# A change to a kernel

A Trainium2 kernel in raw Bass. Each change is traced through the code before it is run; then its result is given, and at the end why.

## The inputs

From the reference program:

~~~python
D_MODEL = 2048
BATCH = 1
SEQ = 256
DEPTH = 1
N_MIXERS = 2
N_HEADS = 16
HEAD_DIM = 128
N_KV_GROUPS = 4
HEADS_PER_GROUP = N_HEADS // N_KV_GROUPS
CMP_BLOCK = 32
CMP_STRIDE = 16
CMP_HIDDEN = 2 * HEAD_DIM
SEL_BLOCK = 64
SEL_TOPK = 16
WINDOW = 512
Q_BLOCK = 128
N_GATES = 3
KV_WIDTH = N_KV_GROUPS * HEAD_DIM
NSA_IN_COLS = N_HEADS * HEAD_DIM + 6 * KV_WIDTH + N_GATES * N_HEADS
REL_BUCKETS = 32
REL_MAX_DIST = 128
SSM_GROUP = 16
SSM_GROUPS = D_MODEL // SSM_GROUP
SSM_STATE = 64
D_FF = ((8 * D_MODEL + 2) // 3 + 255) // 256 * 256
N_NSA_LAYERS = (DEPTH + N_MIXERS - 1) // N_MIXERS
N_S5_LAYERS = DEPTH // N_MIXERS
RMS_EPS = 1e-6
NEG_INF = -1e30
FORCE_SCORE = 1e9
CHUNK = 64
MLSTM_HEADS = 8
MLSTM_WIDTH = D_MODEL
MLSTM_HEAD_DIM = MLSTM_WIDTH // MLSTM_HEADS
QK_CONV_WIDTH = 4
POOL_GROUPS = 4
POOL_WIDTH = D_MODEL // 2
POOL_GROUP_DIM = POOL_WIDTH // POOL_GROUPS
POOL_WINDOWS = (2, 4, 8, 16)
_drawn_inputs = setup_inputs
def setup_inputs(seed=0):
    out = dict(first_inputs(seed))
    for name, value in second_inputs(seed + 1).items():
        if name != "x":
            out[name + "_2"] = value
    return out
def setup_inputs(seed=0):
    import zlib
    import numpy as np
    out = dict(_drawn_inputs(seed))
    spreads = {}
    factors = {'mix_norm_g': 3.259,
     'cmp_pos_k': 7.917,
     'mlstm_i_bias_2': 64.0,
     'qk_conv_b_2': 8.0,
     'mlstm_norm_w_2': 3.088,
     'ffn_norm_g': 4.253,
     'cmp_pos_v': 2.715}
    for name, (base, spread) in spreads.items():
        noise = np.random.default_rng([zlib.crc32(name.encode()), seed]).standard_normal(out[name].shape)
        drawn = base * np.exp(spread * noise) if base else spread * noise
        out[name] = jnp.asarray(drawn.astype(out[name].dtype))
    for name, factor in factors.items():
        out[name] = (out[name] * factor).astype(out[name].dtype)
    return out
~~~

## The kernel

This version passes the check below. Parts that the changes do not touch are left out, as marked.

~~~python
import math
from contextlib import ExitStack, contextmanager
import numpy as np
import concourse.bass as bass
from concourse import mybir
F32 = mybir.dt.float32
F32R = mybir.dt.float32r
ACT = mybir.ActivationFunctionType
ALU = mybir.AluOpType
P = 128
S = 256
D = 2048
TT = S // P
KT = D // P
# ... lines 15 to 27 left out
BLK, FT = 512, 4
HB, HT = BLK // 2, FT // 2
CC = 1024
NB = KT // 2
ND = FKT // 2
RING = 4
AHEAD = 3
NUP = FF // BLK
# ... lines 36 to 43 left out
C_DOWN = C_UP + 2 * NUP * NB
C_ML = C_DOWN + 4 * ND
C_MG = C_ML + 1 + 4 * NML
C_WO = C_MG + 4 * NMG
CHUNKS = C_WO + 4 * NB
NARROW = (C_G1, C_ML + NB)
B_KV, B_G1, B_VC, B_Q = 0, 8, 9, 13
B_OUT = B_Q + 2 * GROUPS
B_UP = B_OUT + 4
B_DOWN = B_UP + 2 * NUP
B_ML = B_DOWN + 4
# ... lines 55 to 69 left out
MIX, FFN, FINAL, PRE = range(4)
# ... lines 71 to 97 left out
        self.engine, self.done, self.start, self.k, self.i, self.per = engine, done, 0, 0, 0, 0
# ... lines 99 to 112 left out
def program(nc, d):
# ... lines 114 to 120 left out
    x_hl = sb("x_hl", [P, KT, 2, S], F32R)
    h = sb("h", [P, KT, S])
# ... lines 123 to 125 left out
    gains = sb("gains", [P, 4, KT])
    gain2 = sb("gain2", [P, KT])
    stat = sb("stat", [P, 2, S])
    with ExitStack() as early:
        sq = sb("sq", [P, FT, S], scope=early)
# ... lines 131 to 170 left out
    with ExitStack() as s2:
# ... lines 172 to 177 left out
        down_turn = sb("down_turn", [P, FT, S], scope=s2)
        f_squares = f_a[:, :, :].rearrange("p t c -> p (t c)").rearrange("p (f s) -> p f s", f=FT)
    with ExitStack() as s3:
        ya_lead = sb("ya_lead", [P, 32], scope=s3)
        ya_hl = sb("ya_hl", [P, KT, 2, S], F32R, scope=s3)
        yb_hl = sb("yb_hl", [P, 2 * len(POOLS), 2, S], F32R, scope=s3)
        with ExitStack() as s3a:
# ... lines 185 to 187 left out
            head_gain = sb("head_gain", [P, KT], scope=s3a)
# ... lines 189 to 201 left out
            g_bias = sb("g_bias", [P, 2 * MH], scope=s3a)
            g_t = sb("g_t", [P, 3, TT, MH], scope=s3a)
            g_max = sb("g_max", [P, MH, TT], scope=s3a)
            dec = sq[:, 0:3, :].rearrange("p a b -> p (a b)").rearrange("p (n c) -> p n c", n=2)
# ... lines 206 to 208 left out
        with ExitStack() as s3b:
            m_hl = sb("m_hl", [P, KT, 2, S], F32R, scope=s3b)
# ... lines 211 to 226 left out
    m_01 = ctx.enter_context(nc.psum_tensor("misc01", [P, 2 * BLK], F32))
# ... lines 228 to 232 left out
    chunks_done = sem("chunks_done")
    taken = sem("taken")
# ... lines 235 to 240 left out
    xh_ready, x_ready = sem("xh_ready"), sem("x_ready")
    sq_ready, stats_ready, stats_sum = sem("sq_ready"), sem("stats_ready"), sem("stats_sum")
# ... lines 243 to 253 left out
    cur_in, cur_free, decay_in = sem("cur_in"), sem("cur_free"), sem("decay_in")
# ... lines 255 to 264 left out
    mn_var, mn_root, o_sig, zg_sig = sem("mn_var"), sem("mn_root"), sem("o_sig"), sem("zg_sig")
# ... lines 266 to 271 left out
    rows_in, hf_done = sem("rows_in"), sem("hf_done")
# ... lines 273 to 275 left out
    x_sq = [sq[:, :, :], q_t[:, :, :]] + [k_flat[:, n * FT * S:(n + 1) * FT * S].rearrange("p (a s) -> p a s", s=S) for n in range(2)]
# ... lines 277 to 287 left out
    def parts(at, j):
        w, whole = w_hl[at.slot(j)], raw[at.slot(j)][:, :]
        if at.n == 0 and at.at(j) in NARROW:
            both = w[:, :, :].rearrange("p a c -> p (a c)").rearrange("p (k a c) -> p k a c", k=KT, a=2)
            return both[:, :, 0, :], both[:, :, 1, :], whole.rearrange("p (k c) -> p k c", k=KT)
        return w[:, 0, :], w[:, 1, :], whole
    h_rows = h[:, :, :].rearrange("p k s -> p (k s)").rearrange("p (t d) -> p t d", t=TT)
    def row_block(n):
        return h_rows[:, :, n * BLK:(n + 1) * BLK]
    by_features = m_01[:, :].rearrange("p (f s) -> p f s", f=FT)
# ... lines 298 to 306 left out
    def ml_block(i, b):
        if isinstance(i, int) and i == 0 and b == 0:
            return Pos(C_ML), B_ML
        return Pos(C_ML + 1 + b * NB, i, NML), B_ML + 1 + i * ML_PART + ML_UNITS[b]
    def ml_set(i, b):
        return ml_block(i, b)[1] % 2
# ... lines 313 to 343 left out
    def _(pool):
# ... lines 345 to 353 left out
        pool.wait_ge(chunks_done, 2)
        for dst, name in ((w2[:, :, :, :], "w2"), (pos[:, :, :], "pos"), (valid[:, :], "valid")):
            pool.dma_start(dst, d[name]).then_inc(small_in, 16)
        pool.wait_ge(u_ready, 1)
        pool.dma_start(u_dram, u_row[:, :]).then_inc(u_out, 16)
        pool.wait_ge(u_out, 16)
        pool.dma_start(bias[:, :, 0:S], bass.AP(tensor=u_dram.tensor, offset=0,
                                              ap=[[1, P], [2 * S, HEADS], [1, S]])).then_inc(bias_in, 16)
        pool.wait_ge(bias_in, 16)
        near = (S - (CB - 1) - P + CS - 1) // CS
        g.tensor_copy(bias[:, :, S:S + near], bias[:, :, P + CB - 1:S:CS])
        g.memset(bias[:, :, S + near:S + NC], NEG)
        own.link(g.tensor_copy(bias[:, :, S + NC:S + 2 * NC], bias[:, :, CB - 1:S:CS]))
        def load_bias(gi):
            pool.dma_start(bias_g[:, :, :], bias[:, bass.ds(gi * HPG, HPG), :]).then_inc(bg_in, 16)
        def group(gi, first=False, last_group=False):
            for n in range(HPG):
                if n == 1:
                    if not first:
                        pool.wait_ge(o_done, gi * HPG)
                    for b in range(2):
                        g.tensor_copy(v_g[:, b, :, :], v_sw[:, b, :, bass.ds(gi * DH, DH)])
                    g.tensor_copy(v_cg[:, :], v_c[:, gi, :]).then_inc(vg_ready, 1)
                if n == HPG - 1 and not last_group:
                    pool.wait_ge(masked, gi * HPG + HPG)
                    load_bias(gi + 1)
                pool.wait_ge(share_ready, gi * HPG + (n + 1))
                pr, sh = prob[n % 2], share[n % 2]
                for b, t, lo, w in ((1, 0, O_SEL, P), (1, 1, O_SEL + P, S), (2, 0, O_WIN, P), (2, 1, O_WIN + P, S)):
                    last = g.tensor_tensor(pr[:, lo:lo + w], pr[:, lo:lo + w],
                                           sh[:, b, t:t + 1].to_broadcast([P, w]), ALU.mult)
                last.then_inc(probs_ready, 1)
        pool.wait_ge(taken, B_Q)
        pool.wait_ge(x_ready, KT)
        pool.wait_ge(sq_ready, 4)
        pool.dma_start(h_rows, d["x_rows"]).then_inc(rows_in, 16)
        pool.wait_ge(kvc_ready, 1)
        load_bias(0)
        g.memset(prob_ct[:, :].bitcast(F32), 0.0)
        group(0, first=True)
# ... lines 394 to 400 stand in the diff
        pool.wait_ge(g_row_ready, 1)
        pool.dma_start(g_dram, g_row).then_inc(g_out, 16)
        pool.wait_ge(g_out, 16)
        pool.dma_start(decay[:, :, P:TRI], bass.AP(tensor=g_dram.tensor, offset=0,
                                                 ap=[[0, P], [S, MH], [1, S]])).then_inc(g_bc_in, 16)
        pool.wait_ge(decay_ready, MH // 2)
        g.tensor_copy(dec[:, :, :], decay[:, 0:2, :]).then_inc(dec_ready, 1)
        with pool.Fori(1, 4) as i:
            pool.wait_ge(cur_free, i)
            g.tensor_copy(dec[:, :, :], decay[:, bass.ds(i * 2, 2), :]).then_inc(dec_ready, 1)
            pool.dma_start(cur[:, :], d["cur"][i]).then_inc(cur_in, 16)
        pool.wait_ge(chunks_done, C_WO)
        for dst, name in ((gain_row, "final"), (post_row, "post")):
            pool.dma_start(dst[:, :], bass.AP(tensor=d[name].tensor, offset=0, ap=[[0, P], [1, D]])).then_inc(post_in, 16)
        for n, (t, q) in enumerate(((0, 2), (0, 3), (1, 2))):
            pool.wait_ge(y_scaled, n + 1)
            g.tensor_tensor(piece(y_t, t, q), piece(y_t, t, q), piece(h_rows, t, q), ALU.add).then_inc(y2_ready, 1)
    @block.scalar
    def _(act):
        own = Chain(act, act_own)
        a = nc.scalar.activation
        def split(at, j):
            if not at.exists(j):
                return
            act.wait_ge(raw_ready[at.slot(j)], (at.lap(j) + 1) * 16)
            if at.after_first_lap(j):
                act.wait_ge(chunks_done, at.at(j) - (RING - 1))
            high, _, whole = parts(at, j)
            a(high, whole, ACT.Copy).then_inc(hi_ready, 1)
        def take_cross(done, unit, src, dst):
            act.wait_ge(chunks_done, done)
            if not isinstance(unit, int) or unit > 0:
                act.wait_ge(taken, unit)
            a(dst, src, ACT.Copy).then_inc(crossed, 1)
        def splits(at, count, extras=None, unit=None, the_set=0):
            for j in range(count):
                split(at, j + AHEAD)
                if unit is not None and j == count // 2:
                    take_cross(at.at(j), unit, sums(the_set)[1], cross[:, :, :])
                if extras and j in extras:
                    extras[j]()
            if unit is not None:
                take_cross(at.at(count), unit + 1, sums(the_set + 1)[1], cross[:, :, :])
        def operand(kt, n, src=None):
            gain = gain2[:, kt] if n is None else gains[:, n, kt]
            a(x_hl[:, kt, 0, :], h[:, kt, :] if src is None else src, ACT.Copy, scale=gain).then_inc(xh_ready, 1)
        def block_operand(n, gain, count, src=turn):
            act.wait_ge(hf_done, count)
            for f in range(FT):
                operand(bass.ds(n * FT + f, 1), gain, src[:, f:f + 1, :])
        def root(n, count, cols=slice(0, S + TT)):
            act.wait_ge(var_ready, count)
            a(rms[:, n, cols], rtmp[:, cols], ACT.Sqrt).then_inc(rms_ready, 1)
        def square(dst, src, free, scale=1.0):
            if free is not None:
                act.wait_ge(stats_ready, free)
            return a(dst, src, ACT.Square, scale=scale)
        act.dma_start(gains[:, :, :], d["gains"]).then_inc(gains_in, 16)
# ... lines 459 to 477 left out
        def square_x(n):
            square(x_sq[n], h[:, 4 * n:4 * n + 4, :], None).then_inc(sq_ready, 1)
# ... lines 480 to 483 left out
        splits(Pos(C_KV + NB), NB, {3: lambda: root(MIX, 1)}, B_KV + 2)
# ... lines 485 to 527 left out
                if real(gi, n - 1) and not late:
                    exps(gi, n - 1)
            elif last_head(gi, n - 2):
                take_pt(gi, n - 2)
        def attentions(gi, slots=NB):
            return {s: lambda s=s: attention(gi, s) for s in range(slots)}
        splits(Pos(C_Q), NB, {0: lambda: hidden_gelu(1)}, B_Q, B_Q)
        splits(Pos(C_Q + NB), NB, attentions(0), B_Q + 2, B_Q)
        with act.Fori(1, GROUPS - 1) as gi:
            splits(Pos(C_Q + NB, gi, NB), NB, attentions(gi), gi * 2 + (B_Q + 2), B_Q)
        def out_operand(n):
            block_operand(n, FFN, n + 1)
        def row_squares(n):
            act.wait_ge(taken, B_OUT + n + 1)
            if n == 0:
                act.wait_ge(stats_sum, 1)
            else:
                act.wait_ge(rows_squared, n)
            for t, spare in enumerate((stat, cross)):
                last = a(flat(spare[:, :, :]), row_block(n)[:, t, :], ACT.Square, accum_out=ffn_sq[:, t, n:n + 1])
            last.then_inc(rows_squared, 1)
        splits(Pos(C_OUT), 2 * NB, attentions(3, ATT_SLOTS + 1))
        splits(Pos(C_OUT + 2 * NB), NB, {0: lambda: row_squares(0), 2: lambda: out_operand(0), 4: lambda: row_squares(1),
                                         6: lambda: out_operand(1)})
        splits(Pos(C_OUT + 3 * NB), NB, {2: lambda: row_squares(2), 4: lambda: out_operand(2)})
        def up_high(i):
            act.wait_ge(ft_done, i + 1)
            a(f_hl[:, bass.ds(i * FT, FT), 0, :], turn[:, :, :], ACT.Copy).then_inc(fh_ready, 1)
        def up(i, first):
            at = Pos(C_UP, i, 2 * NB)
            splits(at, NB, {2: lambda: row_squares(3), 3: lambda: out_operand(3), 6: lambda: root(FFN, 2, slice(S, S + TT))} if first else
                   {4: lambda: up_high(i - 1)})
            act.wait_ge(chunks_done, at.at(NB))
            act.wait_ge(taken, i * 2 + B_UP)
            if first:
                act.wait_ge(rms_ready, 2)
            for t in range(TT):
                last = a(f_a[:, t, :], up_set(0)[:, t, :], ACT.Sigmoid, scale=col(FFN, t))
            last.then_inc(up_sig, 1)
            splits(Pos(C_UP + NB, i, 2 * NB), NB)
# ... lines 568 to 585 stand in the diff
                   {4: lambda n=n: down_operand(n - 1), 6: lambda n=n: down_squares(n - 1)})
        def token_sigmoid(i, b, dst, done):
            for t in range(TT):
                last = a(dst[:, t, :], by_tokens(i, b)[:, t, :], ACT.Sigmoid, scale=col(PRE, t))
            last.then_inc(done, 1)
        def zg_sigmoid(i):
            at = ml_block(i, 5)[0]
            act.wait_ge(chunks_done, at.at(NB))
            token_sigmoid(i, 5, z_gate, zg_sig)
        def ya_high(i):
            act.wait_ge(yat_done, i + 1)
            for f in range(FT):
                kt = i * FT + f
# ... lines 599 to 605 stand in the diff
                act.wait_ge(first_normed, 1)
            else:
                act.wait_ge(taken, ml_block(i, 0)[1] + 2)
            a(t2[:, 0:2, :], t1[:, 2:4, :], ACT.Sigmoid).then_inc(z_sig, 1)
            if first:
                splits(Pos(C_ML + NB), 1)
                take_cross(C_ML + NB + 1, B_ML + 2, sets[(B_ML + 2) % 2][LOW:LOW + 2 * MH, 0:S], cross[0:2 * MH, 0, :])
            def softplus():
                act.wait_ge(g2_pre, 1)
                own.link(a(g_t[:, 1, :, :], g_t[:, 0, :, :], ACT.Exp))
                a(g_t[:, 1, :, :], g_t[:, 1, :, :], ACT.Ln, bias=1.0).then_inc(g2_log, 1)
            def yb_high():
                act.wait_ge(yb_made, i + 1)
                a(yb_hl[:, bass.ds(i * 2, 2), 0, :], t2[:, 2:4, :], ACT.Copy).then_inc(ybh_ready, 1)
            def conv_sigmoid(n):
                act.wait_ge(conv_ready, i * 2 + (n + 1))
                a(t2[:, :, :], t1[:, :, :], ACT.Sigmoid).then_inc(conv_sig, 1)
            def decays(pair):
                act.wait_ge(decay_arg, 1)
                for k in (2 * pair, 2 * pair + 1):
                    for t in range(TT):
                        part = decay[:, k, t * P:(t + 1) * P + t * P]
                        last = a(part, part, ACT.Exp, bias=g_max[:, k, t:t + 1])
                if pair == MH // 2 - 1:
                    last = a(emm[:, :, :], emm[:, :, :], ACT.Exp)
                last.then_inc(decay_ready, 1)
            splits(ml_block(i, 1)[0], NB, {5: yb_high, 2: softplus} if first else {6: yb_high},
                   ml_block(i, 1)[1], ml_set(i, 1))
            splits(ml_block(i, 2)[0], NB, {4: lambda: conv_sigmoid(0)}, ml_block(i, 2)[1], ml_set(i, 2))
            decay_steps = {k: lambda k=k: decays(k) for k in range(MH // 2)} if first else {}
            splits(ml_block(i, 3)[0], NB, {4: lambda: conv_sigmoid(1)} | decay_steps)
            def take_pmt(n):
                act.wait_ge(mpt_done, i * 2 + (n + 1))
                a(pm_t[:, :], m[1][:, 0:TRI], ACT.Copy).then_inc(mpt_ready, 1)
            def square_head(n):
                act.wait_ge(mh_done, i * 2 + (n + 1))
                for t in range(TT):
                    last = a(t1[:, t, :], m[2 + n][:, t * MD:(t + 1) * MD], ACT.Square, accum_out=head_sq[:, t, n:n + 1])
                last.then_inc(mh_sq, 1)
            def head_roots():
                act.wait_ge(mn_var, i + 1)
                a(flat(head_sq[:, :, :]), flat(head_sq[:, :, :]), ACT.Sqrt).then_inc(mn_root, 1)
            at = ml_block(i, 4)[0]
            splits(at, NB, {4: lambda: take_pmt(0), 6: lambda: square_head(0)})
            act.wait_ge(chunks_done, at.at(NB))
            token_sigmoid(i, 4, o_gate, o_sig)
            splits(ml_block(i, 5)[0], NB, {0: lambda: take_pmt(1), 2: lambda: square_head(1), 4: head_roots})
# ... lines 653 to 655 left out
        def merge_gate(at, b, dst, done):
            act.wait_ge(chunks_done, at.at(NB))
# ... lines 658 to 680 left out
        def square_out(n, t):
            if n < 3:
                act.wait_ge(chunks_done, C_WO + (n + 1) * NB)
            elif t == 0:
                act.wait_ge(half_out, 1)
            else:
                act.wait_ge(chunks_done, CHUNKS)
            if n > 0:
                act.wait_ge(out_squared, 2 * n + t - 1)
            a(flat(sq[:, 2 * t:2 * t + 2, :]), sets[(B_WO + n) % 2][:, t * BLK:(t + 1) * BLK], ACT.Square,
# ... lines 691 to 714 left out
    def _(dve):
# ... lines 716 to 724 left out
        def splits(at, count, extras=None, urgent=None, half=None):
            for j in range(count):
                if urgent and j in urgent:
                    urgent[j]()
                split(at, j + AHEAD)
                if half and j == count // 2:
                    dve.wait_ge(chunks_done, at.at(count // 2))
                    half()
                if extras and j in extras:
                    extras[j]()
            dve.wait_ge(chunks_done, at.at(count))
        def psum(number):
            return sets[number % 2][:, :].rearrange("p (f s) -> p f s", f=FT)
        def summed(dst, unit, the_set, no_cross):
            dve.wait_ge(crossed, unit + (1 - no_cross))
            return tt(dst, sums(the_set)[0], cross[:, :, :], ALU.add)
        def halves(dst):
            return [dst[:, h * HT:(h + 1) * HT, :] for h in range(2)]
        def operand(kt, n, count, src=None):
            gain = gain2[:, kt] if n is None else gains[:, n, kt]
            dve.wait_ge(xh_ready, count)
            stt(x_hl[:, kt, 1, :], h[:, kt, :] if src is None else src, gain, x_hl[:, kt, 0, :].bitcast(F32),
                ALU.mult, ALU.subtract).then_inc(x_ready, 1)
        def variance(count, bank=0, width=S + TT):
            dve.wait_ge(stats_sum, count)
            own.link(v.tensor_scalar(rtmp[:, 0:width], m[bank][:, 0:width], 1.0 / D, EPS, ALU.mult, ALU.add))
            v.reciprocal(rtmp[:, 0:width], rtmp[:, 0:width]).then_inc(var_ready, 1)
# ... lines 752 to 766 left out
        tt(gain2[:, :], gains[:, FINAL, :], gains[:, PRE, :], ALU.mult)
        def add_x_squares(dst, src, count):
            dve.wait_ge(sq_ready, count)
            own.link(tt(x_sq[dst], x_sq[dst], x_sq[src], ALU.add))
        def add_squares(src, k, count, first):
            dve.wait_ge(sq_ready, count)
# ... lines 773 to 779 left out
        def take(unit, the_set, no_cross, dst, norm, scale=None):
            own.link(summed(dst, unit, the_set, no_cross))
# ... lines 782 to 785 left out
        def take_block(at, unit, the_set, no_cross, dst, norm, scale=None, free=None, **steps):
# ... lines 787 to 791 left out
            splits(at, NB, half=take_low, **steps)
# ... lines 793 to 801 left out
        def first_half():
            dve.wait_ge(u_out, 16)
            summed(kv_c[:, 0, 0:HT, :], B_KV, B_KV, 0).then_inc(taken, 1)
        def all_x_squares():
            add_x_squares(0, 2, 4)
            add_squares(sq, 0, 4, True)
        def low_sums():
            dve.wait_ge(chunks_done, NB - 1)
# ... lines 810 to 816 left out
        summed(kv_c[:, 0, HT:, :], B_KV + 1, B_KV + 1, 0).then_inc(taken, 1)
# ... lines 818 to 821 left out
        splits(Pos(C_KV + NB), NB, {2: lambda: variance(1)}, half=rows_normed)
        take(B_KV + 3, B_KV + 3, 0, high_rows, MIX)
        v.memset(blk_hl[:, :, :, GROUPS * NC:LOW].bitcast(F32), 0.0)
        for n in range(2):
            def blk_input(n=n):
# ... lines 827 to 829 left out
                for half in range(2):
                    src = kv_c[:, n, :, :].rearrange("p g (c l) -> p l g c", l=CS)[:, :, :, half:half + NC]
                    tt(blk_in[:, half * CS:(half + 1) * CS, :, :], src,
                       pos[:, n, half * CS:(half + 1) * CS].unsqueeze(2).unsqueeze(3)
# ... lines 834 to 838 left out
            def take_keys(half, n=n):
                unit = B_KV + 4 + 2 * n + half
                split_in_two = "p g (t s) -> p g t s"
                dst = k_all[:, half * HT:(half + 1) * HT, KC:].rearrange("p g (t n s) -> p g n t s", t=TT, n=2)[:, :, n, :, :]
# ... lines 843 to 846 left out
            splits(Pos(C_KV + (2 + n) * NB), NB, {1: blk_input, 3: blk_low}, half=lambda: take_keys(0))
# ... lines 848 to 967 left out
        def add_rows(unit, n):
            dst = row_block(n)
# ... lines 970 to 976 left out
        def turns(dst, src, done, ready, steps=(0, 1, 2, 3), free=None):
# ... lines 978 to 986 left out
            return {s: lambda s=s: step([a for a in range(QUARTERS) if steps[a] == s]) for s in steps}
        def block_operands(n, gain, count, src=turn):
            for f in range(FT):
                operand(bass.ds(n * FT + f, 1), gain, count + FT, src[:, f:f + 1, :])
        def turned_rows(n, number, steps):
            if number == B_OUT:
                free = (x_ready, KT + FT * n) if n > 0 else None
            else:
                free = (x_ready, 2 * KT + FT * n) if n > 0 else None
            return turns(turn if number == B_OUT else down_turn, row_block(n), hf_done, (taken, number + n + 1), steps, free)
        def out_block(n):
            add_rows(B_OUT + n, n)
        def out_operands(n):
            block_operands(n, FFN, KT + n * FT)
        def first_out():
            dve.wait_ge(rows_in, 16)
            dve.wait_ge(chunks_done, C_OUT + 14)
            out_block(0)
        def row_variance():
            dve.wait_ge(rows_squared, 4)
            sums = rtmp[:, S:S + TT]
            own.link(v.tensor_reduce(sums, ffn_sq[:, :, :], mybir.AxisListType.X, ALU.add))
            own.link(v.tensor_scalar(sums, sums, 1.0 / D, EPS, ALU.mult, ALU.add))
            v.reciprocal(sums, sums).then_inc(var_ready, 1)
        splits(Pos(C_OUT), 2 * NB, heads_out(3, ATT_SLOTS + 1) | {14: first_out}, softmaxes(3, ATT_SLOTS))
        out_block(1)
        splits(Pos(C_OUT + 2 * NB), NB, turned_rows(0, B_OUT, (0, 0, 1, 1)) | {3: lambda: out_operands(0)}
               | turned_rows(1, B_OUT, (4, 4, 5, 5)) | {7: lambda: out_operands(1)})
        out_block(2)
        splits(Pos(C_OUT + 3 * NB), NB, turned_rows(2, B_OUT, (0, 1, 2, 3)) | {5: lambda: out_operands(2)})
        out_block(3)
        def up_low(i):
            dve.wait_ge(fh_ready, i + 1)
            kts = bass.ds(i * FT, FT)
            tt(f_hl[:, kts, 1, :], turn[:, :, :], f_hl[:, kts, 0, :].bitcast(F32), ALU.subtract).then_inc(f_ready, 1)
        def turned_up(i):
            return turns(turn, f_b[:, :, :], ft_done, (taken, i * 2 + (B_UP + 2)))
        def up(i, first):
            splits(Pos(C_UP, i, 2 * NB), NB, turned_rows(3, B_OUT, (0, 0, 1, 1)) | {3: lambda: out_operands(3), 5: row_variance} if first else
                   turned_up(i - 1) | {5: lambda: up_low(i - 1)})
            if first:
                dve.wait_ge(rms_ready, 2)
            def gated():
                dve.wait_ge(up_sig, i + 1)
                for t in range(TT):
                    last = stt(f_a[:, t, :], up_set(0)[:, t, :], col(FFN, t), f_a[:, t, :], ALU.mult, ALU.mult)
                last.then_inc(taken, 1)
            dve.wait_ge(*((x_ready, 2 * KT) if first else (f_ready, i)))
            splits(Pos(C_UP + NB, i, 2 * NB), NB, {1: gated})
            dve.wait_ge(taken, i * 2 + (B_UP + 1))
            for t in range(TT):
                last = stt(f_b[:, t, :], up_set(1)[:, t, :], col(FFN, t), f_a[:, t, :], ALU.mult, ALU.mult)
            last.then_inc(taken, 1)
        up(0, True)
# ... lines 1041 to 1047 stand in the diff
        for n in range(4):
            splits(Pos(C_DOWN + n * ND), ND, turned_rows(n - 1, B_DOWN, (0, 1, 2, 3)) | {5: lambda n=n: down_operands(n - 1)} | final_squares(n - 1, 7)
                   if n else turned_up(NUP - 1) | {5: lambda: up_low(NUP - 1)})
            add_rows(B_DOWN + n, n)
        def second_variance():
            dve.wait_ge(rms_ready, 3)
            own.link(tt(rtmp[:, :], rms[:, FINAL, :], rms[:, FINAL, :], ALU.mult))
            own.link(tt(rtmp[:, :], rtmp[:, :], m[3][:, 0:S + TT], ALU.mult))
            own.link(v.tensor_scalar(rtmp[:, :], rtmp[:, :], 1.0 / D, EPS, ALU.mult, ALU.add))
            v.reciprocal(rtmp[:, :], rtmp[:, :]).then_inc(var_ready, 1)
        def z_silu_tokens(i):
            dve.wait_ge(zg_sig, i + 1)
            dve.wait_ge(o_sig, i + 1)
            for t in range(TT):
                last = stt(z_gate[:, t, :], by_tokens(i, 5)[:, t, :], col(PRE, t), z_gate[:, t, :], ALU.mult, ALU.mult)
            last.then_inc(taken, 2)
        def ya_product(i):
            dve.wait_ge(taken, ml_block(i, 5)[1] + 1)
            dve.wait_ge(cur_free, i + 1)
            tt(hn, hn, z_gate, ALU.mult).then_inc(ya_made, 1)
        def ya_low(i):
            dve.wait_ge(yah_ready, i + 1)
            for f in range(FT):
                kt = i * FT + f
                last = stt(ya_hl[:, kt, 1, :], by_features[:, f, :], head_gain[:, kt:kt + 1], ya_hl[:, kt, 0, :].bitcast(F32),
                           ALU.mult, ALU.subtract)
            last.then_inc(ya_ready, 1)
        def mlstm(i, first):
            at, number = ml_block(i, 0)
# ... lines 1077 to 1083 stand in the diff
                dve.wait_ge(rms_ready, 4)
                own.link(tt(rms[:, PRE, :], rms[:, PRE, :], rms[:, FINAL, :], ALU.mult))
                tt(t1[:, :, :], t1[:, :, :], rows(PRE), ALU.mult).then_inc(first_normed, 1)
                splits(Pos(C_ML + NB), 1)
                dve.wait_ge(crossed, B_ML + 3 - NO_CROSS_ML)
                own.link(tt(g_fm[:, :], sets[(B_ML + 2) % 2][0:2 * MH, 0:S], cross[0:2 * MH, 0, :], ALU.add))
                tt(g_fm[:, :], sets[(B_ML + 2) % 2][0:2 * MH, S:2 * S], g_fm[:, :], ALU.add).then_inc(taken, 1)
                dve.wait_ge(taken, B_ML + 3)
                tt(g_fm[:, :], g_fm[:, :], rms[0:2 * MH, PRE, 0:S], ALU.mult).then_inc(gates_normed, 1)
            else:
                splits(at, NB, {0: lambda: z_silu_tokens(i - 1), 1: lambda: ya_product(i - 1), 4: lambda: ya_low(i - 1)},
                       half=lambda: take(number, the_set, no_cross, t1[:, 0:2, :], PRE))
                take(number + 1, the_set + 1, no_cross, t1[:, 2:4, :], PRE)
            def z_silu():
                dve.wait_ge(z_sig, i + 1)
                own.link(tt(t1[:, 2:4, :], t1[:, 2:4, :], t2[:, 0:2, :], ALU.mult))
            def gate_inputs():
                dve.wait_ge(gt_done, 1)
                dve.wait_ge(decay_in, 4 * 16)
                own.link(tt(g_pre[:, :, :], m[3][:, 0:TT * 2 * MH].rearrange("p (t h) -> p t h", t=TT),
                            g_bias[:, :].unsqueeze(1).to_broadcast([P, TT, 2 * MH]), ALU.add))
                forget = g_pre[:, :, MH:2 * MH]
                stt(g_t[:, 0, :, :], forget, -1.0, forget, ALU.mult, ALU.min).then_inc(g2_pre, 1)
            def log_forget():
                dve.wait_ge(g2_log, 1)
                stt(g_t[:, 0, :, :], g_pre[:, :, MH:2 * MH], 0.0, g_t[:, 1, :, :], ALU.min, ALU.subtract).then_inc(g2_f, 1)
            def cumulated():
                dve.wait_ge(f_done, 1)
                sums = m[3][:, 0:TT * MH].rearrange("p (t h) -> p t h", t=TT)
                v.tensor_copy(g_t[:, 1, :, :], sums)
                tt(g_t[:, 2, :, :], g_pre[:, :, 0:MH], sums, ALU.subtract).then_inc(g_ready, 1)
            def row_copy():
                dve.wait_ge(g_row_done, 1)
                v.tensor_copy(g_row, m[2][0:MH, 0:S]).then_inc(g_row_ready, 1)
            def arguments(pair):
                dve.wait_ge(g_bc_in, 16)
                for t in range(TT):
                    part = slice(t * P, (t + 1) * P + t * P)
                    for k in (2 * pair, 2 * pair + 1):
                        last = v.tensor_tensor_reduce(out=decay[:, k, part], in0=decay[:, k, P:P + (t + 1) * P],
# ... lines 1124 to 1155 left out
            def convolve(b, params, k):
                if k == 0:
                    dve.wait_ge(taken, ml_block(i, b)[1] + 2)
# ... lines 1159 to 1174 left out
            def together(*steps):
                return lambda: [step() for step in steps]
# ... lines 1177 to 1179 left out
            else:
# ... lines 1181 to 1183 left out
                extras = {k: together(*steps) for k, steps in enumerate(doublings)} | {5: take_mixed, 7: yb_low}
            take_block(*ml_block(i, 1), ml_set(i, 1), no_cross, cq[:, :, 3:S + 3], PRE, extras=extras)
# ... lines 1186 to 1193 left out
            take_block(*ml_block(i, 2), ml_set(i, 2), no_cross, cq[:, :, 3:S + 3], PRE, free=(conv_ready, i * 2 + 1),
                       extras=extras)
            taps = {k: lambda k=k: convolve(2, K_CONV, k) for k in range(4)}
            splits(ml_block(i, 3)[0], NB, taps | {5: lambda: silu(km[:, :, :], 1, 1.0)})
            take_tokens(ml_block(i, 3)[1], [vm[:, t, :] for t in range(TT)], PRE)
# ... lines 1199 to 1221 left out
            def head_norms():
                dve.wait_ge(mn_root, i + 1)
                dve.wait_ge(o_sig, i + 1)
# ... lines 1225 to 1230 left out
            splits(ml_block(i, 4)[0], NB, {2: lambda: head_probs(0), 6: lambda: head_probs(1)})
            splits(ml_block(i, 5)[0], NB, {3: head_vars, 5: head_norms})
# ... lines 1233 to 1240 left out
        def turned_merge(i, steps=(0, 1, 2, 3)):
            return turns(m_turn, m_t[:, :, :], mgt_done, (mg_made, i + 1), steps)
# ... lines 1243 to 1259 left out
        def first_layer_out(t, q):
            stt(piece(h_rows, t, q), piece(h_rows, t, q), col(FINAL, t), gain_row[:, q * BLK:(q + 1) * BLK],
# ... lines 1262 to 1296 left out
        dve.wait_ge(chunks_done, CHUNKS)
# ... lines 1298 to 1305 left out
    def _(pe):
# ... lines 1307 to 1356 left out
        def chunk(at, j, wait, emit):
# ... lines 1358 to 1360 left out
            emit().then_inc(chunks_done, 1)
        def unit(at, j0, number, the_set, n, ready, hl, emit, steps, first_wait=None):
            if first_wait is not None:
                pe.wait_ge(*first_wait)
            else:
                await_set(number)
            for j in range(n):
# ... lines 1368 to 1370 left out
                if steps and j0 + j in steps:
                    steps[j0 + j]()
        def gemm_tokens(at, the_set, n=NB, ready=None, hl=x_hl, steps=None):
            for j in range(n):
                kts = (2 * j, 2 * j + 1)
                chunk(at, j, ready(kts[1]) if ready else None, lambda: block_tokens(at, j, sets[the_set % 2], hl, kts, j == 0))
                if steps and j in steps:
                    steps[j]()
        def gemm(at, number, the_set, n=NB, ready=None, hl=x_hl, emit=(unit_features, unit_features), steps=None,
                 first_wait=None):
            for half in range(2):
                unit(at, half * (n // 2), number + half, the_set + half, n // 2, ready if half == 0 else None, hl,
                     emit[half], steps, first_wait if half == 0 else None)
        def narrow(at, out):
            pe.wait_ge(lo_ready, at.at(0) + 1)
            w = w_hl[at.slot(0)][:, :, :].rearrange("p a c -> p (a c)")
            for kt in range(KT):
                last = mm(out[:, 0:2 * S], w[:, kt * 2 * LOW:(kt + 1) * 2 * LOW], x_hl[:, kt, :, :], start=kt == 0, stop=kt == KT - 1,
                          skip_group_check=True)
            last.then_inc(chunks_done, 1)
        def operand_ready(count):
            return lambda kt: (x_ready, count + kt + 1)
# ... lines 1393 to 1405 left out
        def first_chunk(j):
# ... lines 1407 to 1409 left out
            for k, kt, f in tiles:
# ... lines 1411 to 1414 left out
                if j % 2 == 0 and f == 0:
                    pe.wait_ge(x_ready, kt + 1)
# ... lines 1417 to 1423 left out
            last.then_inc(chunks_done, 1)
# ... lines 1425 to 1428 left out
        for n in range(1, 4):
            gemm(Pos(C_KV + n * NB), B_KV + 2 * n, B_KV, steps={1: lambda: stats(0, 0, 1)} if n == 1 else None)
# ... lines 1431 to 1438 left out
        def compression(at, j, out, n, kts):
# ... lines 1440 to 1444 left out
            last.then_inc(chunks_done, 1)
# ... lines 1446 to 1515 left out
                if last_head(gi, n - 2):
                    transposes(gi, n - 2)
            else:
                if real(gi, n - 2):
                    values(gi, n - 2)
                if real(gi, n - 1) and not (n == 1 and isinstance(gi, int) and gi == 0) and not last_head(gi, n - 1):
                    transposes(gi, n - 1)
        def attentions(gi, slots=NB):
            return {s: lambda s=s: attention(gi, s) for s in range(slots)}
        gemm(Pos(C_Q), B_Q, B_Q, steps={2: hidden, 5: compressed}, first_wait=(taken, B_VC + 1))
        gemm(Pos(C_Q + NB), B_Q + 2, B_Q, steps=attentions(0))
        with pe.Fori(1, GROUPS - 1) as gi:
            gemm(Pos(C_Q + NB, gi, NB), gi * 2 + (B_Q + 2), B_Q, steps=attentions(gi))
        def heads_ready(kt):
            return (o_ready, kt + 1)
        await_set(B_OUT)
        at, slot = Pos(C_OUT), 0
        for block_no, j0, count in ((0, 0, 6), (1, 0, 6), (0, 6, 2), (1, 6, 2)):
            for j in range(j0, j0 + count):
                kts = (2 * j, 2 * j + 1)
                if (block_no, j) == (1, 0):
                    await_set(B_OUT + 1)
                chunk(at, slot, heads_ready(kts[1]),
                      lambda: block_tokens(at, slot, sets[(B_OUT + block_no) % 2], o_hl, kts, j == 0))
                if slot < ATT_SLOTS:
                    attention(3, slot)
                slot += 1
        def back_by_features(src, done):
            for f in range(FT):
                for t in range(TT):
                    last = nc.tensor.transpose(by_features[:, f, t * P:(t + 1) * P], src[:, t, f * P:(f + 1) * P], ident[:, :])
            last.then_inc(done, 1)
        await_set(B_OUT + 2)
        gemm_tokens(Pos(C_OUT + 2 * NB), B_OUT + 2, hl=o_hl)
        await_set(B_OUT + 3)
        gemm_tokens(Pos(C_OUT + 3 * NB), B_OUT + 3, hl=o_hl)
        def up(i, first):
            await_set(i * 2 + B_UP)
            gemm_tokens(Pos(C_UP, i, 2 * NB), B_UP, ready=operand_ready(KT) if first else None)
            await_set(i * 2 + (B_UP + 1))
            gemm_tokens(Pos(C_UP + NB, i, 2 * NB), B_UP + 1)
# ... lines 1557 to 1565 stand in the diff
        def ya_by_features(i):
            pe.wait_ge(ya_made, i + 1)
            pe.wait_ge(mp_ready, i * 2 + 2)
            pe.wait_ge(mpt_ready, i * 2 + 2)
            pe.wait_ge(yb_made, i + 1)
            back_by_features(hn, yat_done)
        def mlstm(i, first):
            at, number = ml_block(i, 0)
            def norms():
# ... lines 1575 to 1581 stand in the diff
            def gate_inputs():
                pe.wait_ge(gates_normed, 1)
                for t in range(TT):
                    last = nc.tensor.transpose(m[3][:, t * 2 * MH:(t + 1) * 2 * MH], g_fm[:, t * P:(t + 1) * P],
                                               ident[0:2 * MH, 0:2 * MH])
                last.then_inc(gt_done, 1)
            def mixed():
                pe.wait_ge(pool_ready, i + 1)
                pe.wait_ge(cur_in, i * 16 + 16)
                if not first:
                    pe.wait_ge(ya_ready, i)
                for o in range(2):
                    for c in range(2):
                        w = P_W + c * PG + o * P
                        last = mm(m[1][:, o * S:(o + 1) * S], cur[:, w:w + P], t2[:, c, :], start=c == 0, stop=c == 1)
                last.then_inc(mix_done, 1)
            def forget_sums():
                pe.wait_ge(g2_f, 1)
                mm(m[3][:, 0:MH], tri, g_t[:, 0, 0, :], start=True, stop=True)
                mm(m[3][:, MH:2 * MH], ones[:, :], g_t[:, 0, 0, :], start=True, stop=False)
                mm(m[3][:, MH:2 * MH], tri, g_t[:, 0, 1, :], start=False, stop=True).then_inc(f_done, 1)
            def g_rows():
                pe.wait_ge(g_ready, 1)
                for t in range(TT):
                    last = nc.tensor.transpose(m[2][0:MH, t * P:(t + 1) * P], g_t[:, 2, t, :], ident[:, :])
                last.then_inc(g_row_done, 1)
            gemm(ml_block(i, 1)[0], ml_block(i, 1)[1], ml_set(i, 1),
                 steps={1: gate_inputs, 3: mixed, 4: forget_sums, 5: g_rows} if first else {4: mixed})
            gemm(ml_block(i, 2)[0], ml_block(i, 2)[1], ml_set(i, 2))
            await_set(ml_block(i, 3)[1])
            gemm_tokens(ml_block(i, 3)[0], ml_set(i, 3))
            def head_scores(n):
                pe.wait_ge(qkv_ready, i * 2 + 2)
                if first and n == 0:
                    pe.wait_ge(decay_arg, 1)
                if not (first and n == 0):
                    pe.wait_ge(mp_ready, i * 2 + n)
                if n == 0:
                    pe.wait_ge(yb_made, i + 1)
                for t in range(TT):
                    for k in range(2):
# ... lines 1623 to 1632 left out
            def head_values(n):
                pe.wait_ge(mpt_ready, i * 2 + (n + 1))
                if n == 0:
                    pe.wait_ge(taken, ml_block(i, 3)[1] + 1)
# ... lines 1637 to 1642 left out
            await_set(ml_block(i, 4)[1])
            gemm_tokens(ml_block(i, 4)[0], ml_set(i, 4),
                        steps={1: lambda: head_scores(0), 3: lambda: head_transposes(0), 4: lambda: head_values(0),
                               5: lambda: head_scores(1), 7: lambda: head_transposes(1)})
            await_set(ml_block(i, 5)[1])
            gemm_tokens(ml_block(i, 5)[0], ml_set(i, 5), steps={1: lambda: head_values(1)})
# ... lines 1649 to 1651 left out
        def merge(i, first):
            for b, (n, hl, ready) in enumerate((
                    (NB, x_hl, None), (NB, x_hl, None), (NB, ya_hl, lambda kt: (ya_ready, kt // FT + 1)),
                    (NB // 2, yb_hl, lambda kt: (yb_ready, kt // 2 + 1)))):
                if first and b == 0:
                    pe.wait_ge(o_sig, 4)
# ... lines 1658 to 1661 left out
                steps = None
                if b == 0:
                    steps = {2: lambda: ya_by_features(3)} if first else None
                gemm_tokens(Pos(C_MG + b * NB, i, NMG), B_MG + b, n, ready, hl, steps)
# ... lines 1666 to 1683 left out
        for j in range(NB - RING, NB):
            half_tokens(at, j, out, m_hl, (2 * j, 2 * j + 1), 1, j == NB - 1).then_inc(chunks_done, 1)
# ... lines 1686 to 1716 left out
def lay_out(a):
# ... lines 1718 to 1723 left out
    first = halves(part[0])[0].reshape(2, NB // 2, P, CC).transpose(1, 0, 2, 3).reshape(NB, P, CC)
    stream = [first] + [halves(part[n])[0] for n in (1, 2, 4)]
    def gate_chunk(w):
        out = np.zeros((1, P, KT, LOW), np.float32)
        out[0, :, :, :w.shape[1]] = w.reshape(KT, P, w.shape[1]).transpose(1, 0, 2)
# ... lines 1729 to 1742 left out
    at = 0
# ... lines 1744 to 1768 left out
    return {
        "x": a["x"][0].T.reshape(KT, P, S).transpose(1, 0, 2),
        "x_rows": a["x"][0].reshape(TT, P, D).transpose(1, 0, 2),
        "weights": np.concatenate(stream, axis=0),
        "gains": np.stack([vec(a["mix_norm_g"][0]), vec(a["ffn_norm_g"][0]), vec(a["final_norm_g"]),
# ... lines 1774 to 1794 left out
~~~

## The check

Each version is built for the chip and then run in the instruction-level simulator with its race detector on. The run must end, and the outputs must be finite and agree with the reference within bounds. A version can fail by a data race, a semaphore race, a deadlock, NaN or inf, wrong values, a read of memory that it has not written, or a refusal by the build. The simulator fills memory that was never written with NaN and refuses most reads of bytes that still belong to an earlier tile. The race detector takes semaphore waits and drains, with what follows from them, as order. Queue order serves between TensorE's matmuls and transposes, except in the row-tile case below; on another engine it does not order a compute instruction's write after an earlier compute instruction's read, whatever the distance. It also counts as data races, when nothing orders them, two engines on one PSUM bank and 32-partition quadrant, reads included; two matmuls from different row tiles of one tiling mode into one bank and quadrant; and two Pool instructions in which different Q7 cores both read or both write the same 16 partitions, the cores being counted from each operand's start partition. A wait on an engine's compute instruction covers its earlier compute instructions. Most reads of SBUF or PSUM bytes last written under another tensor's name are refused, padding included.

## Change 1, to the kernel above

~~~diff
--- before.py
+++ after.py
@@ -394,7 +394,8 @@
         with pool.Fori(1, GROUPS - 1) as gi:
             group(gi)
         group(GROUPS - 1, last_group=True)
-        pool.wait_ge(chunks_done, C_ML)
+        pool.wait_ge(x_ready, 3 * KT)
+        pool.wait_ge(sq_ready, 12)
         for dst, name in ((causal, "causal"), (tri, "tri"), (g_bias[:, :], "g_bias"), (head_gain[:, :], "head_gain")):
             pool.dma_start(dst, d[name]).then_inc(decay_in, 16)
         pool.dma_start(cur[:, :], d["cur"][0]).then_inc(cur_in, 16)
@@ -568,18 +569,16 @@
         up(0, True)
         with act.Fori(1, NUP) as i:
             up(i, False)
-        def block_turned(n):
-            return down_turn if n < 3 else by_features
         def down_operand(n):
-            block_operand(n, None, 4 + n + 1, block_turned(n))
+            block_operand(n, None, 4 + n + 1, down_turn)
         def down_squares(n):
             act.wait_ge(x_ready, 2 * KT + FT * (n + 1))
             if n == 0:
                 act.wait_ge(rows_squared, 4)
-            square(sq[:, :, :], block_turned(n)[:, :, :], 1 + 2 * n).then_inc(sq_ready, 1)
+            square(sq[:, :, :], down_turn[:, :, :], 1 + 2 * n).then_inc(sq_ready, 1)
             for f in range(FT):
                 kt = n * FT + f
-                last = square(f_squares[:, f, :], block_turned(n)[:, f, :], None, gains[:, FINAL, kt:kt + 1])
+                last = square(f_squares[:, f, :], down_turn[:, f, :], None, gains[:, FINAL, kt:kt + 1])
             last.then_inc(sq_ready, 1)
         for n in range(4):
             splits(Pos(C_DOWN + n * ND), ND, {4: lambda: up_high(NUP - 1)} if n == 0 else
@@ -599,7 +598,7 @@
                 last = a(ya_hl[:, kt, 0, :], by_features[:, f, :], ACT.Copy, scale=head_gain[:, kt:kt + 1])
             last.then_inc(yah_ready, 1)
         def mlstm(i, first):
-            splits(ml_block(i, 0)[0], NB, {1: lambda: down_operand(3), 2: lambda: down_squares(3), 6: lambda: root(FINAL, 3)} if first else
+            splits(ml_block(i, 0)[0], NB, {0: lambda: down_operand(3), 2: lambda: down_squares(3), 6: lambda: root(FINAL, 3)} if first else
                    {0: lambda: zg_sigmoid(i - 1), 3: lambda: ya_high(i - 1)}, ml_block(i, 0)[1], ml_set(i, 0))
             if first:
                 root(PRE, 4)
@@ -1041,7 +1040,7 @@
         with own.loop(1, NUP, 0) as i:
             up(i, False)
         def down_operands(n):
-            block_operands(n, None, 2 * KT + n * FT, down_turn if n < 3 else by_features)
+            block_operands(n, None, 2 * KT + n * FT, down_turn)
         def final_squares(j, first):
             return {first: lambda: add_squares(sq, 0, 5 + 2 * j, j == 0),
                     first + 1: lambda: add_squares(f_squares, 1, 6 + 2 * j, j == 0)}
@@ -1077,7 +1076,7 @@
             the_set = ml_set(i, 0)
             no_cross = NO_CROSS_ML + 3 * i
             if first:
-                splits(at, NB, {1: lambda: down_operands(3)} | final_squares(3, 3) | {6: lambda: variance(3, 2), 7: second_variance}, half=lambda: summed(
+                splits(at, NB, {0: lambda: down_operands(3)} | final_squares(3, 3) | {6: lambda: variance(3, 2), 7: second_variance}, turned_rows(3, B_DOWN, (0, 0, 0, 0)), half=lambda: summed(
                     t1[:, 0:2, :], number, the_set, NO_CROSS_ML).then_inc(taken, 1))
                 summed(t1[:, 2:4, :], number + 1, the_set + 1, NO_CROSS_ML).then_inc(taken, 1)
                 dve.wait_ge(taken, number + 2)
@@ -1557,9 +1556,6 @@
         up(0, True)
         with pe.Fori(1, NUP) as i:
             up(i, False)
-        def last_down_by_features():
-            pe.wait_ge(taken, B_DOWN + 4)
-            back_by_features(row_block(3), hf_done)
         for n in range(4):
             await_set(B_DOWN + n)
             gemm_tokens(Pos(C_DOWN + n * ND), B_DOWN + n, ND, (lambda kt: (f_ready, kt // FT + 1)) if n == 0 else None, f_hl)
@@ -1575,7 +1571,7 @@
                 stats(0, 2, 9)
                 stats(1, 3, 9)
             gemm(at, number, ml_set(i, 0), ready=operand_ready(2 * KT) if first else None,
-                 steps={0: last_down_by_features, 5: norms} if first else {2: lambda: ya_by_features(i - 1)}, first_wait=None if first else (o_sig, i))
+                 steps={5: norms} if first else {2: lambda: ya_by_features(i - 1)}, first_wait=None if first else (o_sig, i))
             if first:
                 await_set(B_ML + 2)
                 narrow(Pos(C_ML + NB), sets[(B_ML + 2) % 2])
~~~

### Trace

**Step 1. The hunks.**
1. Pool: `pool.wait_ge(chunks_done, C_ML)` becomes `x_ready >= 3 * KT` and `sq_ready >= 12`. It precedes the DMAs into `causal`, `tri`, `g_bias`, `head_gain` and `cur`.
2. ACT: `block_turned` goes. `down_operand(3)` and `down_squares(3)` now read SBUF `down_turn` instead of PSUM `by_features` (`m_01`).
3. ACT, first ML block: `down_operand(3)` moves from slot 1 to slot 0.
4. DVE: `down_operands(3)` reads `down_turn`.
5. DVE, first ML block: `down_operands(3)` moves to slot 0, and `turned_rows(3, B_DOWN, (0, 0, 0, 0))` is added as `urgent`.
6. PE: `last_down_by_features` is removed, with its `taken >= B_DOWN + 4` wait and its `hf_done` increment.
7. PE: the step 0 entry goes; `norms` stays at step 5.

**Step 2. Constants.** KT = 16 and FT = 4. FF is 5632, so a down block has ND = 22 chunks. The ML block has NB = 8 chunks, in two units of four; each of those chunks covers four kt.

**Step 3. Pool counts.** Can the new wait be met, and by what? DVE `operand` gives `x_ready` 16 for MIX, 16 for FFN and 16 for the down blocks, so 48 is the last operand of `down_operands(3)`. `square_x` gives `sq_ready` 4, and each `down_squares` gives 2, so 12 is the second increment of `down_squares(3)`. DVE's own counts agree: `final_squares(3, 3)` waits 5 + 6 = 11 and 6 + 6 = 12. Both printed semaphores rise from one engine each, and the waits name final values of that phase. No different increment can meet them.

**Step 4. The dropped chunk wait.** Could the pool DMAs now land while PE still reads `f_hl`? DVE reaches `down_operands(3)` only after the n = 3 `splits`, which ends in `dve.wait_ge(chunks_done, at.at(count))`, here C_ML. So `x_ready` 48 carries chunk C_ML with it. The new wait is stronger than the old one. It also covers both kinds of new late read of `down_turn`: DVE's operands by `x_ready`, ACT's operand and square reads by `sq_ready`.

DVE's later `f_squares` read at slot 4 is not covered by it. Under the old wait, though, these DMAs could begin at C_ML, before `down_squares(3)` had even written `f_squares`; the version that passed therefore already had them free of that region. That part does not change.

**Step 5. `hf_done`.** ACT waits `block_operand(n, None, 4 + n + 1, ...)`, which is 8 for n = 3. PE used to give the eighth. Now `turns(..., hf_done, ...)` must give it. The body of `step` is left out; printed calls with (0, 0, 1, 1) and (0, 1, 2, 3) each stand for one count, so one per full set of quarters is what the consumers need. With (0, 0, 0, 0) the returned dictionary has the single key 0 and its list is all four quarters, last included. A grouped list already occurs in (0, 0, 1, 1), where the last group holds quarters 2 and 3.

**Step 6. Order at slot 0, for a deadlock.** DVE `splits(at, count, extras, urgent, half)`: the new positional argument is `urgent`, which runs before `split(at, 3)`; `extras[0]` runs after it.
- DVE `urgent[0]` waits `taken >= B_DOWN + 4`, made by `add_rows(3)` just before, and `x_ready >= 32 + 12 = 44`, made by `down_operands(2)` in block n = 3 slot 5. Both are past.
- ACT slot 0 does `split(at, 3)` first. Its chunk wait is `at.at(3) - 3` = C_ML, already met. Then `down_operand(3)` waits `hf_done` 8, from DVE's urgent step.
- DVE `split(at, 3)` needs ACT's high part, issued before ACT blocks. `down_operands(3)` then waits `xh_ready` 32 + 12 + 4 = 48, from ACT slot 0.
- PE chunk 3 needs `x_ready` 48; chunks 0 to 2 need 36, 40 and 44, already present. ACT `split(5)` at slot 2 needs C_ML + 2 only.

ACT slot 2 then waits `x_ready` 48 and `stats_ready` 7, the latter from the n = 3 adds at slots 7 and 8. No cycle forms.

**Step 7. Overwriting `down_turn`.** Does ACT finish reading block 2 before DVE rewrites it? `down_squares(2)` reads `down_turn` at ACT's n = 3 slot 6. The `free` wait covers only the operand reads. But DVE at n = 3 slot 8 runs `add_squares(f_squares, 1, 10, ...)`, which waits `sq_ready` 10, the increment on the last of those squares. A wait on an engine's compute instruction covers its earlier compute instructions, so all ACT reads are finished before the ML block's transposes. DVE's own reads are behind the `x_ready` 44 wait.

**Step 8. Reading what was just written.** The Vector engine page of the Trainium skill warns that its drain does not make a same-engine read after write safe. The transposes read `row_block(3)` after the `taken` wait on `add_rows`. `down_operands(3)` reads `down_turn` after `xh_ready` 48, which follows `hf_done` 8. Both pairs have a semaphore.

**Step 9. Lifetime of `down_turn`.** It belongs to `s2`, whose space `s3` takes again. Which `s3` writes can now come too early? In printed order the first are pool's DMAs, closed in step 4, and `t1[:, 0:2, :]` at DVE slot 4. That write waits for `chunks_done` C_ML + 4, which needs `x_ready` 48, so DVE's reads are complete; it also waits `crossed`, raised by ACT's slot 4 `take_cross` after the slot 2 squares. The second half of `t1`, `t2` and the rest are later still. Exact addresses are left out, but every printed write is ordered after the reads, and nothing printed writes `s3` space between the transposes and those reads.

**Step 10. The removed PE block.** What leaned on its wait? Set reuse is still guarded by `await_set` in `unit` and by `x_ready`; `first_wait` stays None for the first block. The `m_01` banks lose one writer and two readers, so `mixed` on `m[1]` gains freedom only. `by_features` is still defined for `ya_by_features`. `norms` uses banks 2 and 3 and keeps its place.

**Step 11. Operands.** `down_turn[:, f:f+1, :]` has the shape of the former view, [P, 1, S], in SBUF; ACT and DVE may both read it there. Values equal the former transpose of the same rows. `gain2` indexing is unchanged.

**Step 12. Weighing.** The riskiest new access is the late reading of `down_turn` while `s3` tensors reuse that space. For the pool DMAs the added `x_ready` and `sq_ready` waits close it; for `t1`, the chunk and `crossed` waits do. The left-out `step` body and allocation lines leave a small doubt. The forecast is a pass.

Verdict before the run: it passes the check (chance of passing: 83 in 100).

### Result

The version passed the check. It also gave the right result on a Trainium2 chip.

## Why change 1 passed

A near version failed with a data race:

~~~text
RaceCondition: Single-core race (core 0)
WRITE(down_turn) without proper synchronization with prior op WRITE(g_bias) that updates decay_in to 48, but this WRITE only waited on decay_in >= 0. The prior op is SDMA packets on SWDGE queue 0 (qPoolDynamic) engines 0,1,2,3,4,5,6,7,8,9,10,11,12,13,14,15 (#14 on engine 0).
Prior Instruction I-286 :  PL DMACopy out=[dt.float32@g_bias_set:[[16, 128], [1, 16]]] in=[dt.float32@in_g_bias_set:[[16, 128], [1, 16]]] queue=qPoolDynamic mode=Copy oob_is_err=True cce_op=AluOpType.bypass single_packet=False ant_dge_precooked=False  update:S[decay_in]+=16
[cut]
~~~

From that version to this one:

~~~diff
--- before.py
+++ after.py
@@ -395,5 +395,6 @@
             group(gi)
         group(GROUPS - 1, last_group=True)
-        pool.wait_ge(chunks_done, C_ML)
+        pool.wait_ge(x_ready, 3 * KT)
+        pool.wait_ge(sq_ready, 12)
         for dst, name in ((causal, "causal"), (tri, "tri"), (g_bias[:, :], "g_bias"), (head_gain[:, :], "head_gain")):
             pool.dma_start(dst, d[name]).then_inc(decay_in, 16)
~~~

The fragile place is memory reuse. `down_turn` has scope `s2`. The message shows that a write to it conflicts with the `g_bias` DMA, so the two share bytes; `g_bias` belongs to `s3a`. The change makes DVE write `down_turn` once more, by `turned_rows(3, B_DOWN, (0, 0, 0, 0))` at the start of the first ML block, after chunk C_ML has been counted.

The near version lets the pool DMAs start at `pool.wait_ge(chunks_done, C_ML)`. DVE passes the same count at the end of the last down block, and then transposes. Nothing orders the `g_bias` DMA against those transposes, and DVE had "only waited on decay_in >= 0". That is the reported race.

Here the DMAs wait for `x_ready` at 3 * KT = 48 and `sq_ready` at 12. The 48th `x_ready` comes from the last DVE operand of `down_operands(3)`, after the transposes and DVE's reads. The 12th `sq_ready` is the last increment of `down_squares(3)`, after ACT's reads. The rule comes from the check: semaphore waits, with what follows from them, are order.

In the kernel before the change, block 3 was transposed by PE into `by_features` in PSUM, so `down_turn` had no access after C_ML and the old wait sufficed.

The trace in hindsight. The forecast was right. Steps 3 and 4 decided it: `x_ready` reaches 16 + 16 + 16 = 48 and `sq_ready` 4 + 4 * 2 = 12, and the two together cover the late uses of `down_turn`. Step 9 named the same risk and closed it for the pool DMAs and `t1`. Step 5 inferred the single `hf_done` increment from other calls, since the body of `step` is left out; step 9 had no addresses. The pass settles the increment in the simulator. The message confirms that `down_turn` shares bytes with `g_bias`, which the trace could only suppose.

To carry over. When a change makes a buffer of an ended scope live longer, check every DMA into tensors that reuse its bytes: its wait must cover the last new write and the last read on each engine, not the event that used to end the buffer's life.
